# A change to a kernel

A Trainium2 kernel in Tile for eight cores. Each change is traced through the code before it is run; then its result is given, and at the end why.

## The inputs

From the reference program:

~~~python
D_MODEL = 2048
BATCH = 1
SEQ = 256
DEPTH = 2
GRID_W = 64
CTX_LEN = 256
HEAD_DIM = 128
H_A = 4
WIN_H = 8
WIN_W = 16
H_B = 8
KV_B = 2
H_C = 4
DC = HEAD_DIM // 2
Q_BLOCK = 128
ROPE_THETA = 10000.0
EPS = 1e-6
A_W = H_A * HEAD_DIM
B_QW = H_B * HEAD_DIM
B_KW = KV_B * HEAD_DIM
C_W = H_C * HEAD_DIM
GATE_W = 3 * D_MODEL
SPLITS = (A_W, A_W, A_W, A_W, B_QW, B_KW, B_KW, B_QW, C_W, C_W, C_W, C_W, GATE_W)
N_IN = sum(SPLITS)
kernel_name = "hybrid_natten_gqa_diffattn_prefix_dit"
_drawn_inputs = setup_float32
def setup_float32(seed: int = 0) -> dict:
    key = jax.random.key(0)
    ks = jax.random.split(key, 24)
    f32 = jnp.float32
    sd = D_MODEL ** -0.5
    def nrm(k, shape, s):
        return jax.random.normal(k, shape, f32) * s
    return {
        "x": nrm(ks[0], (BATCH, SEQ, D_MODEL), 1.0),
        "c": nrm(ks[1], (BATCH, D_MODEL), 1.0),
        "ctx": nrm(ks[2], (BATCH, CTX_LEN, D_MODEL), 1.0),
        "c_ctx": nrm(ks[3], (D_MODEL,), 1.0),
        "norm_w": 1.0 + nrm(ks[4], (DEPTH, D_MODEL), 0.02),
        "w_ada": nrm(ks[5], (DEPTH, D_MODEL, 3 * D_MODEL), 0.5 * sd),
        "b_ada": nrm(ks[6], (DEPTH, 3 * D_MODEL), 0.01),
        "w_in": nrm(ks[7], (DEPTH, D_MODEL, N_IN), sd),
        "b_gate": nrm(ks[8], (DEPTH, GATE_W), 0.01),
        "rpb": nrm(ks[9], (DEPTH, H_A, 2 * WIN_H - 1, 2 * WIN_W - 1), 0.02),
        "q_norm_w": 1.0 + nrm(ks[10], (DEPTH, HEAD_DIM), 0.02),
        "k_norm_w": 1.0 + nrm(ks[11], (DEPTH, HEAD_DIM), 0.02),
        "lam_q1": nrm(ks[12], (DEPTH, DC), 0.1),
        "lam_k1": nrm(ks[13], (DEPTH, DC), 0.1),
        "lam_q2": nrm(ks[14], (DEPTH, DC), 0.1),
        "lam_k2": nrm(ks[15], (DEPTH, DC), 0.1),
        "subln_w": 1.0 + nrm(ks[16], (DEPTH, HEAD_DIM), 0.02),
        "w_bo_a": nrm(ks[17], (DEPTH, A_W, D_MODEL), A_W ** -0.5),
        "w_bo_b": nrm(ks[18], (DEPTH, B_QW, D_MODEL), B_QW ** -0.5),
        "w_bo_c": nrm(ks[19], (DEPTH, C_W, D_MODEL), C_W ** -0.5),
        "w_out": nrm(ks[20], (DEPTH, D_MODEL, D_MODEL), sd),
        "final_norm_w": 1.0 + nrm(ks[21], (D_MODEL,), 0.02),
    }
def setup_float32(seed=0):
    import zlib
    import numpy as np
    out = dict(_drawn_inputs(seed))
    spreads = {}
    factors = {'norm_w': 8.0,
     'b_ada': 8.0,
     'b_gate': 8.0,
     'rpb': 8.0,
     'q_norm_w': 8.0,
     'k_norm_w': 8.0,
     'lam_q1': 7.184,
     'lam_k1': 5.605,
     'lam_q2': 6.353,
     'lam_k2': 8.0,
     'subln_w': 8.0,
     'final_norm_w': 2.763}
    for name, (base, spread) in spreads.items():
        noise = np.random.default_rng([zlib.crc32(name.encode()), seed]).standard_normal(out[name].shape)
        drawn = base * np.exp(spread * noise) if base else spread * noise
        out[name] = __import__('jax').numpy.asarray(drawn.astype(out[name].dtype))
    for name, factor in factors.items():
        out[name] = (out[name] * factor).astype(out[name].dtype)
    return out
def setup_inputs():
    return {k: jnp.asarray(v).astype(jnp.bfloat16) for k, v in setup_float32(0).items()}
~~~

## The kernel

This version passes the check below. Parts that the changes do not touch are left out, as marked.

~~~python
import math
import numpy as np
import concourse.bass as bass
import concourse.tile as tile
from concourse import mybir
BF = mybir.dt.bfloat16
F16 = mybir.dt.float16
F32 = mybir.dt.float32
I32 = mybir.dt.int32
AF = mybir.ActivationFunctionType
OP = mybir.AluOpType
AX = mybir.AxisListType
GROUP = [list(range(8))]
EPS = 1e-6
# ... lines 15 to 17 left out
def _tables():
# ... lines 19 to 37 left out
    for p in range(8):
# ... lines 39 to 42 left out
        lo = np.arange(128) < 64
# ... lines 44 to 58 left out
def _body(tc, ins, outs, es):
# ... lines 60 to 62 left out
    V, S, G, T, SP = nc.vector, nc.scalar, nc.gpsimd, nc.tensor, nc.sync
    pid = SP.partition_id()
    grp = SP.snap(pid // 4)
# ... lines 66 to 71 left out
    wp = es.enter_context(tc.sbuf_pool(name="wp", bufs=1))
    ap_ = es.enter_context(tc.sbuf_pool(name="act", bufs=1))
    tp = es.enter_context(tc.sbuf_pool(name="tmp", bufs=2))
# ... lines 75 to 77 left out
    def acc(n=512):
        return pacc.tile([128, n], F32, tag="acc", name="acc")
    def ptile(dt=F32, n=512):
        return ptr.tile([128, n], dt, tag="tr", name="tr")
    def after(inst, dep, why):
        tc.add_manual_dep(inst.ins, dep.ins.name, mybir.DependencyInfo(
            mybir.DependencyClass.Sync, mybir.DependencyReason.DATA), reason=why)
    chain = []
    IN_FLIGHT = 3.4
    def wdma(dst, src, paced=True, dep=None):
        n = 1
        for d in src.shape:
            n *= d
        cost = max(0.36, n * 2 / 333e3 * (2 if src.shape[-1] < 256 else 1))
        i = SP.dma_start(out=dst, in_=src)
        if dep is not None:
            after(i, dep, "order")
        if paced:
            tot = 0.0
            for prev, c in reversed(chain):
                if tot >= IN_FLIGHT:
                    after(i, prev, "pace")
                    break
                tot += c
        chain.append((i, cost))
        return i
# ... lines 104 to 109 left out
    G.affine_select(out=ident, in_=ident, pattern=[[1, 128]], compare_op=OP.is_equal, fill=0.0, base=0, channel_multiplier=-1)
# ... lines 111 to 116 left out
    def load_ada(l, parts, paced, first=False):
        src = w_ada[l].rearrange("(k p) n -> p k n", p=128)
        for j in parts:
            for h in range(2):
                t = (wp.tile([128, 8, 256], BF, name="ada", tag="wg%d_%d" % (j, h)) if first
                     else ap_.tile([128, 8, 256], BF, name="ada", tag="adas%d" % h))
                wdma(t[:], src[:, 8 * h:8 * h + 8, bass.ds(pid * 256 + 2048 * j, 256)], paced)
                ada_w[l, j, h] = t
    xT = ap_.tile([128, 2, 512], F32, name="xT")
# ... lines 126 to 144 left out
    def rsqrt(dst, v, n, between=None):
        yi = tp.tile([128, n], I32, tag="rsq_i%d" % n, name="yi")
        y = tp.tile([128, n], F32, tag="rsq_y%d" % n, name="y")
        t = tp.tile([128, n], F32, tag="rsq_t%d" % n, name="t")
        V.tensor_scalar(yi[:], v.bitcast(I32), 1, None, op0=OP.logical_shift_right)
        V.tensor_scalar(y[:].bitcast(I32), yi[:], -1.0, float(0x5F1FFFF9), op0=OP.mult, op1=OP.add)
        c0 = 0.703952253
        for it, (a, b) in enumerate(((-c0, c0 * 2.38924456), (-0.5, 1.5))):
            V.tensor_tensor(t[:], y[:], y[:], op=OP.mult)
            if between:
                between()
            V.scalar_tensor_tensor(t[:], t[:], a, v, op0=OP.mult, op1=OP.mult)
            if between:
                between()
            V.scalar_tensor_tensor(dst if it else y[:], t[:], b, y[:], op0=OP.add, op1=OP.mult)
    def allgather(dst, src, *, pattern="R p f -> S p R f"):
        with tc.collective(replica_groups=GROUP, shared_outs=[dst], sems=1) as cc:
            (recv,) = cc.sems
            inc = cc.remote_dma_broadcast_einops(dst, src, remote_sem=recv, repeat=pattern)
            cc.wait_inc(recv, inc, acquire=[dst])
    def interleave(filler, steps, ratio=1.0):
        due = 0.0
        for _ in steps:
# ... lines 168 to 171 left out
    def drain_gen(g):
        for _ in g:
            pass
# ... lines 175 to 183 left out
    for i in range(2):
        cs = csilu[:, 16 * i:16 * i + 16]
# ... lines 186 to 188 left out
    def ada_cols(l, js):
        for j in js:
            pt = ptile(F32, 16)
            for b in range(2):
                for k in range(16):
                    T.matmul(pt[:, 4 * b:4 * b + 4], ada_w[l, j, k // 8][:, k % 8, b * 128:(b + 1) * 128], cvec[:, k, :],
                             start=k == 0, stop=k == 15)
            o = cp.tile([128, 2, 2], F32, name="ada_%d_%d" % (l, j))
            V.tensor_reduce(o[:], pt[:, 0:8].rearrange("p (b i h) -> p b i h", b=2, i=2), axis=AX.X, op=OP.add)
            bia = vec1[:, 0:28].rearrange("p (b n) -> p b n", b=2)[:, :, 3 * l + j:3 * l + j + 1].to_broadcast([128, 2, 2])
            V.tensor_tensor(o[:], o[:], bia, op=OP.add)
            ada_out[l, j] = o
            yield
    def amul(dst, l):
        nw = vec1[:, 0:28].rearrange("p (b n) -> p b n", b=2)[:, :, 12 + l:13 + l].to_broadcast([128, 2, 2])
        return V.scalar_tensor_tensor(dst.rearrange("p (b i) -> p b i", b=2), ada_out[l, 1][:], 1.0, nw,
                                      op0=OP.add, op1=OP.mult)
# ... lines 206 to 208 left out
    rb0 = [ap_.tile([128, 256], F32, name="rb0_%d" % i, tag="sz%d" % i) for i in range(2)]
    def bcast_cols(cols):
        n = cols.shape[1]
        ps = ptile(F32, 256)
        for i in range(n):
            dgt = tp.tile([128, 128], F32, tag="dgt", name="dgt", bufs=4)
            V.tensor_scalar(dgt[:], ident, cols[:, i:i + 1], None, op0=OP.mult)
            T.matmul(ps[:, i * 128:(i + 1) * 128], ones_f[:], dgt[:], start=True, stop=True)
        return ps
    def own_T():
        for b in range(2):
            pt = ptile(BF, 512)
            for t in range(4):
                T.transpose(pt[:, t * 128:(t + 1) * 128], xown[:, t, b * 128:(b + 1) * 128], identb[:])
            V.tensor_copy(xT[:, b, :], pt[:])
    own_T()
    for t in range(4):
        jk = tp.tile([128, 256], BF, tag="w1k", name="jk", bufs=4)
        S.activation(jk[:], xown[:, t, :], AF.Square, accum_out=ss0[:, t:t + 1])
    allgather(sall0[:], ss0[:])
    tot0 = tp.tile([128, 4], F32, tag="tot", name="tot0")
    V.tensor_reduce(tot0[:], sall0[:].rearrange("p r f -> p f r"), axis=AX.X, op=OP.add)
    V.tensor_scalar(tot0[:], tot0[:], 1.0 / 2048, EPS, op0=OP.mult, op1=OP.add)
    rsqrt(rstd0[:], tot0[:], 4)
    def row0(s):
        V.tensor_copy(rb0[s][:], bcast_cols(rstd0[:, 2 * s:2 * s + 2])[:, 0:256])
    row0(0)
    p1 = ptile(BF, 32)
    for b in range(2):
        T.transpose(p1[:, 14 * b:14 * b + 14], rows1[:, 128 * b:128 * b + 128], identb[0:14, 0:14])
    T.transpose(p1[:, 28:30], rows2[:], identb[0:2, 0:2])
    vec1 = cp.tile([128, 30], F32, name="vec1")
    V.tensor_copy(vec1[:], p1[:, 0:30])
    bgh = cp.tile([128, 2, 6], F32, name="bgh")
    V.tensor_scalar(bgh[:], vec1[:, 0:28].rearrange("p (b n) -> p b n", b=2)[:, :, 6:12], 0.5, None, op0=OP.mult)
    drain_gen(ada_cols(0, (1, 0)))
    a0 = cp.tile([128, 4], F32, name="a0")
    c_done = amul(a0[:], 0)
    w_qkv, w_z, w_g, w_bo, w_o = {}, {}, {}, {}, {}
    NCH = [(0, 2), (2, 4), (4, 6), (6, 10), (10, 13), (13, 16)]
    chunk_of = {k: i for i, (a, b) in enumerate(NCH) for k in range(a, b)}
# ... lines 250 to 265 stand in the diff
            w_z[h] = wp.tile([128, 8, 256], BF, name="wz", tag="wz%d" % h)
            for i, o in enumerate([pid * 128 + grp * 4096 + 1536, 3584 + pid * 128]):
                wdma(w_z[h][:, :, i * 128:(i + 1) * 128], src[:, 8 * h:8 * h + 8, bass.ds(o, 128)])
    def load_g(l, js, dep=None):
        src = w_in[l].rearrange("(k p) n -> p k n", p=128)
        for j in js:
            for h in range(2):
                w_g[j, h] = wp.tile([128, 8, 256], BF, name="wg", tag="wg%d_%d" % (j, h))
                wdma(w_g[j, h][:], src[:, 8 * h:8 * h + 8, bass.ds(6656 + 2048 * j + pid * 256, 256)], dep=dep)
    def load_o(l):
        col = bass.ds(pid * 256, 256)
        def kp(n):
            return ins[n][l].rearrange("(k p) n -> p k n", p=128)[:, :, col]
        for h in range(2):
            w_bo[h] = wp.tile([128, 8, 256], BF, name="wbo", tag="wbo%d" % h)
            w_o[h] = wp.tile([128, 8, 256], BF, name="wo", tag="wo%d" % h)
        wdma(w_bo[0][:, 0:4, :], kp("w_bo_a"))
        wdma(w_bo[0][:, 4:8, :], kp("w_bo_c"))
# ... lines 284 to 301 stand in the diff
        for b in range(2):
            last = V.scalar_tensor_tensor(hown[s][:, 1, b, :], t32[b][:], sh[b], hown[s][:, 0, b, :],
                                          op0=OP.add, op1=OP.subtract)
        hh, hl = (h[s][:].rearrange("p (r b) t -> p r b t", b=2) for h in (h_hi, h_lo))
        mv = [(hh[:, :, b, :], hown[s][:, 0, b, :]) for b in range(2)]
        mv.append((hl.rearrange("p r b t -> p r (b t)"), hown[s][:, 1].rearrange("p b t -> p (b t)")))
        with tc.collective(replica_groups=GROUP, shared_outs=[h_hi[s][:], h_lo[s][:]], sems=3) as cc:
            inc = [cc.remote_dma_broadcast_einops(d, x, remote_sem=cc.sems[i], repeat="R p f -> S p R f")
                   for i, (d, x) in enumerate(mv)]
            for i, (d, x) in enumerate(mv):
                cc.wait_inc(cc.sems[i], inc[i], acquire=[d])
        return last
    lo_done = own_h(0)
    row0(1)
    load_qkv(0, (3,), dep=lo_done, parts=QK)
    load_qkv(0, (4, 5), parts=QK)
    scl = cp.tile([128, 8], F32, name="scl")
    wdma(scl[:], d_sc[bass.ds(pid, 1), :, :].rearrange("o p n -> (o p) n"))
    m1, m2, f_c, f_a = (scl[:, i:i + 1] for i in range(4))
    qkw = cp.tile([128, 2, 2, 128], BF, name="qkw")
    for i, n in enumerate(("q_norm_w", "k_norm_w")):
        wdma(qkw[:, i], ins[n].rearrange("l d -> (l d)").unsqueeze(0).to_broadcast([128, 256]).rearrange("p (l d) -> p l d", l=2))
    lamt = cp.tile([128, 4, 2, 64], BF, name="lamt")
    for i, n in enumerate(("lam_q1", "lam_k1", "lam_q2", "lam_k2")):
# ... lines 326 to 386 stand in the diff
                if not isk:
                    S.copy(qT[:, h, 0, :], pt[:])
                    if hl:
                        V.tensor_tensor(qT[:, h, 1, :], pt[:], qT[:, h, 0, :], op=OP.subtract)
                else:
                    lst = [(0, m1), (1, m2)] if h == 0 else [(2, 128 ** -0.5)]
                    for i, sc in lst:
                        d = kT[:, i, 0, ko:ko + 256]
                        S.activation(d, pt[:], AF.Copy, scale=sc)
                        if hl:
                            V.scalar_tensor_tensor(kT[:, i, 1, ko:ko + 256], pt[:], sc, d, op0=OP.mult, op1=OP.subtract)
                yield
    def scores(l, s, qt, m, qT, kT, nk):
# ... lines 400 to 403 left out
        for i, (a, b) in enumerate(terms):
            T.matmul(ps[:, 0:nk], qT[:, h, a, qt * 128:(qt + 1) * 128], kT[:, m, b, 0:nk],
                     start=i == 0, stop=(i == len(terms) - 1) and not bia)
        if bia:
            T.matmul(ps[:, 256:512], identb[:], bias[l][:, qt, :], start=False, stop=True)
        return ps
    def softmax(ps, nk, tag):
        mx = tp.tile([128, 1], F32, tag="mx", name="mx", bufs=6)
        V.tensor_reduce(mx[:], ps[:, 0:nk], axis=AX.X, op=OP.max, negate=True)
        pe = tp.tile([128, 512], F16, tag="pe" + tag, name="pe")
        sm = tp.tile([128, 1], F32, tag="sm", name="sm", bufs=6)
        S.activation(pe[:, 0:nk], ps[:, 0:nk], AF.Exp, bias=mx[:], accum_out=sm[:])
        return pe, sm
    def recip(sm):
        r = tp.tile([128, 1], F32, tag="rs", name="rs", bufs=6)
        V.reciprocal(r[:], sm[:])
        return r
    def transpose_p(pn, nk, eng):
        pt = ptile(F16, 512)
        for j in range(nk // 128):
            T.transpose(pt[:, j * 128:(j + 1) * 128], pn[:, j * 128:(j + 1) * 128], identh[:])
        o = tp.tile([128, 512], F16, tag="pT", name="pT", bufs=3)
        if eng is S:
            S.copy(o[:, 0:nk], pt[:, 0:nk])
# ... lines 428 to 430 left out
    def attend(l, s, qt, qT, kT, vt, szt, omine, os=None):
# ... lines 432 to 440 left out
        rl = tp.tile([128, 1], F32, tag="rl", name="rl")
        V.tensor_tensor(rl[:], r2[:], neglam[l][:], op=OP.mult)
        V.tensor_scalar(pe2[:, 0:nk], pe2[:, 0:nk], rl[:], None, op0=OP.mult)
        pa = tp.tile([128, 512], F16, tag="pa", name="pa")
# ... lines 445 to 456 left out
        jk = tp.tile([128, 128], BF, tag="sqj", name="sqj")
# ... lines 458 to 476 left out
        T.transpose(pt[:], on[:], identh[:])
        V.scalar_tensor_tensor(omine[:, 0, os], pt[:], subw[l][:], szt[:, 0, qs], op0=OP.mult, op1=OP.mult)
    def both(a, b, lag=3):
        a, b = iter(a), iter(b)
        live = [True, True]
        n = 0
        while any(live):
            for i, g in enumerate((a, b)):
                if live[i] and (i == 0 or n >= lag or not live[0]):
                    try:
                        next(g)
                        yield
                    except StopIteration:
                        live[i] = False
            n += 1
    def silu_z(h, szt, g=8):
        for b in range(2):
            ps = acc()
            for k in range(16):
                T.matmul(ps[:, 0:256], w_z[k // 8][:, k % 8, b * 128:(b + 1) * 128], h(k), start=k == 0, stop=k == 15)
                if k % g == g - 1 and k < 15:
                    yield
            th = tp.tile([128, 256], F32, tag="w1k", name="zth", bufs=4)
            S.activation(th[:], ps[:, 0:256], AF.Tanh, scale=0.5)
            V.scalar_tensor_tensor(szt[:, b, :], th[:], 1.0, ps[:, 0:256], op0=OP.add, op1=OP.mult)
            yield
    def gate_blocks(l, todo, tg, g=8, hf=None):
        for j, b, s in todo:
            h = hf or (lambda k: h_hi[s][:, k, :])
            ps = acc()
            for k in range(16):
                T.matmul(ps[:, 0:256], w_g[j, k // 8][:, k % 8, b * 128:(b + 1) * 128], h(k), start=k == 0, stop=k == 15)
                if k % g == g - 1 and k < 15:
                    yield
            S.activation(tg[s][:, j, b, :], ps[:, 0:256], AF.Tanh, scale=0.5, bias=bgh[:, b, 3 * l + j:3 * l + j + 1])
            yield
    def merge_y(oall, tg, ymine, t0, n):
        for b in range(2):
            tmp = []
            for j, wi, feats in ((0, 0, [(r, 0, r) for r in range(4)]),
                                 (2, 0, [(4 + r, 0, 4 + r) for r in range(4)]),
                                 (1, 1, [(r, 1, r) for r in range(8)])):
                ps = acc()
                for i, (r, which, kk) in enumerate(feats):
                    T.matmul(ps[:, 0:n], w_bo[wi][:, kk, b * 128:(b + 1) * 128], oall[:, r, which, :],
                             start=i == 0, stop=i == len(feats) - 1)
                t = tp.tile([128, 256], F32, tag="w1k", name="ym", bufs=4)
                V.scalar_tensor_tensor(t[:, 0:n], tg[:, j, b, t0:t0 + n], 1.0, ps[:, 0:n], op0=OP.add, op1=OP.mult)
                tmp.append(t)
                if j == 2:
                    V.tensor_tensor(tmp[0][:, 0:n], tmp[0][:, 0:n], tmp[1][:, 0:n], op=OP.add)
            V.tensor_tensor(ymine[:, b, :], tmp[0][:, 0:n], tmp[2][:, 0:n], op=OP.add)
            yield
    def ag3(dst, src):
# ... lines 531 to 551 stand in the diff
    qT0 = [ap_.tile([128, 2, 2, 256], F16, name="qT0_%d" % s, tag="qT0_%d" % s) for s in range(2)]
    sz = [ap_.tile([128, 2, 256], F32, name="sz%d" % s, tag="sz%d" % s) for s in range(2)]
    tg = [ap_.tile([128, 3, 2, 256], F16, name="tg%d" % s) for s in range(2)]
    omine = [ap_.tile([128, 2, 256], F16, name="omine%d" % s, tag="om%d" % s) for s in range(2)]
    ymine = [ap_.tile([128, 2, 256], F16, name="ymine%d" % s, tag="ym%d" % s) for s in range(2)]
    tmc0 = ap_.tile([128, 2, 2, 2, 128], F32, name="tm0_0", tag="tmq0")
    load_z(0)
    load_ada(0, (2,), True)
    tab = cp.tile([128, 4, 2, 128], F32, name="tab")
    wdma(tab[:], d_tab[bass.ds(pid, 1), :, :].rearrange("o p (i t d) -> p (o i) t d", i=4, t=2))
    wmask = cp.tile([128, 256], BF, name="wmask")
    wdma(wmask[:], d_mask[bass.ds(pid, 1), :, :].rearrange("o p n -> (o p) n"))
    rp_s = nc.dram_tensor("rpb_scratch", [2, 7, 64, 128], BF)
    bias = [cp.tile([128, 2, 256], BF, name="bias%d" % l) for l in range(2)]
    pads = []
    for l in range(2):
        pad = cp.tile([7, 128], BF, name="pad%d" % l)
        V.memset(pad[:], 0.0)
        SP.dma_start(out=pad[:, 48:79], in_=ins["rpb"][l, bass.ds(hd, 1), 4:11, :].rearrange("o r c -> (o r) c"))
        pads.append(pad)
    load_g(0, (0,))
    for l in range(2):
        wdma(rp_s[l], pads[l][:].unsqueeze(1).to_broadcast([7, 64, 128]))
    load_g(0, (1,))
    for l in range(2):
        for qt in range(2):
            for r2 in range(2):
                r = 2 * qt + r2
                base = rp_s[l, 3 - r:7 - r]
                src = bass.AP(tensor=base.tensor, offset=base.offset + 63, ap=[[127, 64], [64 * 128, 4], [1, 64]])
                wdma(bias[l][64 * r2:64 * r2 + 64, qt, :].rearrange("p (j k) -> p j k", j=4), src)
    load_ada(1, (1,), True)
    load_g(0, (2,))
    fw = cp.tile([128, 256], BF, name="fw")
    load_o(0)
    load_ada(1, (0,), True)
    wdma(fw[:], ins["final_norm_w"][bass.ds(pid * 256, 256)].unsqueeze(0).to_broadcast([128, 256]))
    neglam, subw = [], []
    exl = [None, None]
    def lam_a():
        for l in range(2):
            pr = tp.tile([128, 2, 64], F32, tag="lamp", name="lamp", bufs=1)
            V.tensor_tensor(pr[:], lamt[:, 0::2, l, :], lamt[:, 1::2, l, :], op=OP.mult)
            sm = tp.tile([128, 2], F32, tag="lams", name="lams")
            V.tensor_reduce(sm[:], pr[:], axis=AX.X, op=OP.add)
            exl[l] = tp.tile([128, 2], F32, tag="lame", name="lame")
            S.activation(exl[l][:], sm[:], AF.Exp)
    def lam_b():
        for l in range(2):
            neglam.append(cp.tile([128, 1], F32, name="neglam%d" % l))
            subw.append(cp.tile([128, 1], F32, name="subw%d" % l))
        li = [0.8 - 0.6 * math.exp(-0.3 * l) for l in range(2)]
        for l in range(2):
            V.tensor_tensor(neglam[l][:], exl[l][:, 1:2], exl[l][:, 0:1], op=OP.subtract)
        for l in range(2):
            V.tensor_scalar(subw[l][:], vec1[:, 28 + l:29 + l], 0.5 * (1 - li[l]), f_c, op0=OP.mult, op1=OP.mult)
        for l in range(2):
            V.tensor_scalar(neglam[l][:], neglam[l][:], -li[l], f_c, op0=OP.add, op1=OP.mult)
# ... lines 610 to 621 stand in the diff
    ad = [ada_cols(0, (2,)), ada_cols(1, (1,)), ada_cols(1, (0,)), ada_cols(1, (2,))]
    def fill_c():
# ... lines 624 to 635 stand in the diff
            next(px, None)
            yield
        drain_gen(ad.pop(0))
# ... lines 639 to 644 stand in the diff
        yield from heads_T(0, tmc0, qT0[0], kT0, 0)
        yield from both(attend(0, 0, 0, qT0[0], kT0, v0, sz[0], omine[0]),
                        attend(0, 0, 1, qT0[0], kT0, v0, sz[0], omine[0]))
    oall = [ap_.tile([128, 8, 2, 256], F16, name="oall%d" % s, tag="ex%d" % s) for s in range(2)]
    qT0x = ap_.tile([128, 2, 2, 256], F16, name="qT0x", tag="qT0_1")
    yall = [ap_.tile([128, 8, 2, 256], F16, name="yall%d" % s, tag="ex%d" % (2 + s)) for s in range(2)]
    g0 = cp.tile([128, 2, 2], F32, name="g0h")
    a1 = cp.tile([128, 4], F32, name="a1")
    hmine = [ap_.tile([128, 2, 256], F16, name="hmine0", tag="hm0")]
    h1x = ap_.tile([128, 2, 16, 128], F16, name="h1x", tag="hhi1")
    hmx = [ap_.tile([128, 2, 128], F16, name="hmx%d" % i, tag="hm1" if i else "hmx") for i in range(2)]
    sqx = [ap_.tile([128, 2, 128], BF, name="sqx%d" % i, tag="om%d" % i) for i in range(2)]
    smx = [cp.tile([128, 1], F32, name="smx%d" % i) for i in range(2)]
# ... lines 658 to 662 left out
    def x_steps(l, tmx, qT, kT, v):
        yield from heads_T(l, tmx, qT, kT, 256)
        yield from both(attend(l, 1, 0, qT, kT, v, sz[1], omine[1]),
                        attend(l, 1, 1, qT, kT, v, sz[1], omine[1]))
    def rstd_of(every, rs):
        tot = tp.tile([128, 2], F32, tag="tot", name="tot")
        V.tensor_reduce(tot[:], every[:].rearrange("p r f -> p f r"), axis=AX.X, op=OP.add)
        V.tensor_scalar(tot[:], tot[:], 1.0 / 2048, EPS, op0=OP.mult, op1=OP.add)
        rsqrt(rs[:], tot[:], 2)
    sqs = {}
    def res_out(s):
        sq = sqs[s] = ap_.tile([128, 2, 256], BF, tag="ym%d" % s, name="sqx")
        for b in range(2):
            ps = acc()
            for k in range(16):
                T.matmul(ps[:, 0:256], w_o[k // 8][:, k % 8, b * 128:(b + 1) * 128], yall[s][:, k // 2, k % 2, :],
# ... lines 679 to 681 left out
            xs = xT[:, b, 256 * s:256 * s + 256]
            V.scalar_tensor_tensor(xs, ps[:, 0:256], g0[:, b, 1 - s:2 - s], xs, op0=OP.mult, op1=OP.add)
            S.activation(sq[:, b, :], xs, AF.Square)
            yield
    def stats_out(s):
        pss = ptile(F32, 16)
        for tt in range(2):
            for b in range(2):
                T.matmul(pss[:, tt:tt + 1], sqs[s][:, b, tt * 128:(tt + 1) * 128], ones_b[:], start=b == 0, stop=b == 1)
        V.tensor_copy(smine[s][:], pss[:, 0:2])
        allgather(sall[s][:], smine[s][:])
    h_sent = {}
    def send_h(s):
        rb = bcast_cols(rst[s][:])
        for b in range(2):
            hx = tp.tile([128, 256], F32, tag="w1k", name="hx", bufs=4)
            c_ = 2 * b + 1 - s
            V.scalar_tensor_tensor(hx[:], xT[:, b, 256 * s:256 * s + 256], a1[:, c_:c_ + 1], rb[:, 0:256],
                                   op0=OP.mult, op1=OP.mult)
            S.activation(hmine[s][:, b, :], hx[:], AF.Identity, bias=ada_out[1, 0][:, b, 1 - s:2 - s])
        allgather(h_hi[s][:].rearrange("p (r b) t -> p r (b t)", b=2), hmine[s][:].rearrange("p b t -> p (b t)"))
    def send_hx(tt):
        rb = bcast_cols(rsx[tt][:])
        for b in range(2):
            hx = tp.tile([128, 256], F32, tag="w1k", name="hx", bufs=4)
            V.scalar_tensor_tensor(hx[:, 0:128], xT[:, b, 256 + 128 * tt:384 + 128 * tt], a1[:, 2 * b:2 * b + 1], rb[:, 0:128],
                                   op0=OP.mult, op1=OP.mult)
            last = S.activation(hmx[tt][:, b, :], hx[:, 0:128], AF.Identity, bias=ada_out[1, 0][:, b, 0:1])
# ... lines 710 to 721 left out
    def stats_x(tt):
        pss = ptile(F32, 16)
        for b in range(2):
            T.matmul(pss[:, 0:1], sqx[tt][:, b, :], ones_b[:], start=b == 0, stop=b == 1)
        V.tensor_copy(smx[tt][:], pss[:, 0:1])
        allgather(sax[tt][:], smx[tt][:])
    def rstd_x(tt):
        tot = tp.tile([128, 1], F32, tag="tot1", name="tot")
        V.tensor_reduce(tot[:], sax[tt][:].rearrange("p r f -> p f r"), axis=AX.X, op=OP.add)
        V.tensor_scalar(tot[:], tot[:], 1.0 / 2048, EPS, op0=OP.mult, op1=OP.add)
        rsqrt(rsx[tt][:], tot[:], 1)
    def fill_x():
        for u, _ in enumerate(gate_blocks(0, [(j, b, 0) for j in range(3) for b in range(2)], tg)):
            if u == 3:
                drain_gen(ad.pop(0))
                amul(a1[:], 1)
            yield
        yield from merge_y(oall[0], tg[0], ymine[0], 0, 256)
        ag3(yall[0][:], ymine[0][:])
        yield from gate_blocks(0, [(0, 0, 1), (0, 1, 1), (1, 0, 1)], tg)
        V.tensor_scalar(g0[:], ada_out[0, 2][:], 0.5, None, op0=OP.mult)
        yield from res_out(0)
        for u, _ in enumerate(gate_blocks(0, [(1, 1, 1), (2, 0, 1), (2, 1, 1)], tg)):
# ... lines 745 to 751 left out
    def fill_all():
        yield from fill_c()
# ... lines 754 to 756 left out
        yield from fill_x()
    def steps_c():
        yield from c_steps()
        ag3(oall[0][:], omine[0][:])
    fa = fill_all()
    for _ in range(5):
        next(fa)
    interleave(fa, steps_c())
    interleave(fa, x_steps(0, tmx0, qT0x, kT0, v0), 1.25)
    ag3(oall[1][:], omine[1][:])
    drain_gen(fa)
    drain_gen(ad.pop(0))
    gb = ap_.tile([128, 256], F32, name="gb")
    gps = bcast_cols(ada_out[1, 2][:, :, 0])
    V.tensor_scalar(gb[:], gps[:], 0.5, None, op0=OP.mult)
    drain_gen(merge_y(oall[1], tg[1], ymine[1], 0, 256))
    ag3(yall[1][:], ymine[1][:])
    xres = ap_.tile([128, 2, 256], F32, name="xres", tag="qT0_0")
    kT1 = ap_.tile([128, 3, 1, 512], F16, name="kT1", tag="kT0")
    qT1 = ap_.tile([128, 2, 1, 256], F16, name="qT1", tag="qT0_1")
    v1 = [ap_.tile([128, 2, 256], F16, name="v1_%d" % s, tag="v%d" % s) for s in range(2)]
    tmc = ap_.tile([128, 2, 1, 2, 128], F16, name="tmc", tag="tmq0")
    tmx = ap_.tile([128, 2, 2, 2, 128], F16, name="tmx", tag="tmq1")
# ... lines 780 to 793 stand in the diff
    stats_x(0)
    out_x(1)
    rstd_x(0)
    kv_c(1, range(4, 9))
    stats_x(1)
    send_hx(0)
    kv_c(1, range(9, 16))
    rstd_x(1)
# ... lines 802 to 815 stand in the diff
        for tt in range(2):
            pt = ptile(F32, 256)
            for b in range(2):
                T.transpose(pt[:, b * 128:(b + 1) * 128], xT[:, b, 256 + tt * 128:256 + tt * 128 + 128], ident)
            S.copy(xres[:, tt, :], pt[:])
        yield from silu_z(hx_at, sz[1], 4)
        yield from gate_blocks(1, [(j, b, 1) for j in range(3) for b in range(2)], tg, 4, hx_at)
    oq = [ap_.tile([128, 2, 128], F16, name="oq%d" % i, tag="om%d" % i) for i in range(2)]
    oaq = [ap_.tile([128, 8, 2, 128], F16, name="oaq%d" % i, tag="ex%d" % i) for i in range(2)]
    def tile1(qt):
# ... lines 826 to 833 stand in the diff
    interleave(f1, steps1(), 1.5)
    drain_gen(f1)
    yq = [ap_.tile([128, 2, 128], F16, name="yq%d" % i, tag="hm%d" % i) for i in range(2)]
    yaq = [ap_.tile([128, 8, 2, 128], F16, name="yaq%d" % i, tag="ex%d" % (2 + i)) for i in range(2)]
    fall = [ap_.tile([128, 8, 256], F16, name="fall%d" % i, tag="hhi%d" % i) for i in range(2)]
    for i in range(2):
        drain_gen(merge_y(oaq[i], tg[1], yq[i], i * 128, 128))
        ag3(yaq[i][:], yq[i][:])
    fin = ap_.tile([128, 2, 256], F16, name="fin", tag="ym0")
    xf = ap_.tile([128, 2, 256], F32, name="xf", tag="sz0")
    fss = [cp.tile([128, 1], F32, name="fss%d" % i) for i in range(2)]
    fsa = [cp.tile([128, 8, 1], F32, name="fsa%d" % i) for i in range(2)]
    rsf = cp.tile([128, 2], F32, name="rsf")
    def last_out(tt):
        ps = acc(256)
        for k in range(16):
            T.matmul(ps[:, 0:256], yaq[tt][:, k // 2, k % 2, :], w_o[k // 8][:, k % 8, :], start=k == 0, stop=k == 15)
        V.tensor_tensor(xf[:, tt, :], ps[:, 0:256], gb[:], op=OP.mult)
        yield
        V.tensor_tensor(xf[:, tt, :], xf[:, tt, :], xres[:, tt, :], op=OP.add)
        jf = tp.tile([128, 256], F32, name="jf", tag="w1k", bufs=4)
        S.activation(jf[:], xf[:, tt, :], AF.Square, accum_out=fss[tt][:])
        yield
        V.tensor_tensor(fin[:, tt, :], xf[:, tt, :], fw[:], op=OP.mult)
        with tc.collective(replica_groups=GROUP, shared_outs=[fall[tt][:], fsa[tt][:]], sems=2) as cc:
            inc = [cc.remote_dma_broadcast_einops(d, x, remote_sem=cc.sems[i], repeat="R p f -> S p R f")
                   for i, (d, x) in enumerate(((fsa[tt][:], fss[tt][:]), (fall[tt][:], fin[:, tt, :])))]
            for i, d in enumerate((fsa[tt][:], fall[tt][:])):
                cc.wait_inc(cc.sems[i], inc[i], acquire=[d])
        yield
    def last_scale(tt, between=None):
        tot = tp.tile([128, 1], F32, tag="totf", name="totf")
        V.tensor_reduce(tot[:], fsa[tt][:].rearrange("p r f -> p f r"), axis=AX.X, op=OP.add)
        V.tensor_scalar(tot[:], tot[:], 1.0 / 2048, EPS, op0=OP.mult, op1=OP.add)
        rsqrt(rsf[:, tt:tt + 1], tot[:], 1, between)
        ot = ap_.tile([128, 8, 256], BF, name="ot%d" % tt, tag="adas%d" % tt)
        V.tensor_scalar(ot[:, 0:6], fall[tt][:, 0:6], rsf[:, tt:tt + 1], None, op0=OP.mult)
        S.activation(ot[:, 6:8], fall[tt][:, 6:8], AF.Copy, scale=rsf[:, tt:tt + 1])
        for q, a, b in ((SP, 0, 6), (S, 6, 8)):
            q.dma_start(out=out[0, tt * 128:(tt + 1) * 128, a * 256:b * 256], in_=ot[:, a:b].rearrange("p r n -> p (r n)"))
    drain_gen(last_out(0))
    lo1 = last_out(1)
    last_scale(0, lambda: next(lo1, None))
    drain_gen(lo1)
    last_scale(1)
~~~

## The check

Each version is built for the chip and then run in the instruction-level simulator with its race detector on. The run must end, and the outputs must be finite and agree with the reference within bounds. A version can fail by a data race, a semaphore race, a deadlock, NaN or inf, wrong values, a read of memory that it has not written, or a refusal by the build. The simulator fills memory that was never written with NaN and refuses most reads of bytes that still belong to an earlier tile. Tile gives a tile its slot at its first write; tiles of one tag take their slots in the order in which the code first writes them, while other ready work may be reordered; a deadlock over slots is found when the kernel is built. The race detector takes semaphore waits and drains, with what follows from them, as order. Queue order serves between TensorE's matmuls and transposes, except in the row-tile case below; on another engine it does not order a compute instruction's write after an earlier compute instruction's read, whatever the distance. It also counts as data races, when nothing orders them, two engines on one PSUM bank and 32-partition quadrant, reads included; two matmuls from different row tiles of one tiling mode into one bank and quadrant; and two Pool instructions in which different Q7 cores both read or both write the same 16 partitions, the cores being counted from each operand's start partition. A wait on an engine's compute instruction covers its earlier compute instructions. Most reads of SBUF or PSUM bytes last written under another tensor's name are refused, padding included.

## Change 1, to the kernel above

~~~diff
--- before.py
+++ after.py
@@ -250,16 +250,17 @@
     def wq(k, a, b):
         i = chunk_of[k]
         return w_qkv[i][:, k - NCH[i][0], a:b]
+    COLS = (0, 128, 256, 384, 416, 448, 576)
     def load_qkv(l, chunks, dep=None, parts=(0, 1, 2, 3, 4, 5)):
         src = w_in[l].rearrange("(k p) n -> p k n", p=128)
         base = pid * 128 + grp * 4096
-        offs = [base, 2048 + pid * 128, base + 512, 3072 + grp * 128, base + 1024, 3328 + grp * 128]
+        offs = [base, 2048 + pid * 128, base + 512, 3072 + pid * 32, 3328 + pid * 32, base + 1024]
         for i in chunks:
             a, b = NCH[i]
             if 0 in parts:
-                w_qkv[i] = wp.tile([128, b - a, 768], BF, name="wqkv", tag="wqkv%d" % i)
+                w_qkv[i] = wp.tile([128, b - a, 576], BF, name="wqkv", tag="wqkv%d" % i)
             for g in parts:
-                wdma(w_qkv[i][:, :, g * 128:(g + 1) * 128], src[:, a:b, bass.ds(offs[g], 128)], dep=dep)
+                wdma(w_qkv[i][:, :, COLS[g]:COLS[g + 1]], src[:, a:b, bass.ds(offs[g], COLS[g + 1] - COLS[g])], dep=dep)
     def load_z(l):
         src = w_in[l].rearrange("(k p) n -> p k n", p=128)
         for h in range(2):
@@ -284,18 +285,20 @@
         wdma(w_bo[1][:], kp("w_bo_b"))
         for h in range(2):
             wdma(w_o[h][:], kp("w_out")[:, 8 * h:8 * h + 8, :])
-    QK, VV = (0, 1, 2, 3), (4, 5)
+    QK, VV = (0, 1, 2, 3, 4), (5,)
     load_qkv(0, (0, 1, 2), parts=QK)
     h_hi = [ap_.tile([128, 16, 256], F16, name="hhi%d" % s, tag="hhi%d" % s) for s in range(2)]
     h_lo = [ap_.tile([128, 16, 256], F16, name="hlo%d" % s, tag="ex%d" % (2 + s)) for s in range(2)]
     hown = [ap_.tile([128, 2, 2, 256], F16, name="hown%d" % s, tag="tmq%d" % s) for s in range(2)]
-    def own_h(s):
+    def own_h(s, dep=None):
         t32 = []
         for b in range(2):
             c_ = 2 * b + 1 - s
             t32.append(tp.tile([128, 256], F32, tag="w1k", name="t32", bufs=4))
-            V.scalar_tensor_tensor(t32[b][:], xT[:, b, 256 * s:256 * s + 256], a0[:, c_:c_ + 1], rb0[s][:],
-                                   op0=OP.mult, op1=OP.mult)
+            i = V.scalar_tensor_tensor(t32[b][:], xT[:, b, 256 * s:256 * s + 256], a0[:, c_:c_ + 1], rb0[s][:],
+                                       op0=OP.mult, op1=OP.mult)
+            if dep is not None:
+                after(i, dep, "order")
         sh = [ada_out[0, 0][:, b, 1 - s:2 - s] for b in range(2)]
         for b in range(2):
             S.activation(hown[s][:, 0, b, :], t32[b][:], AF.Identity, bias=sh[b])
@@ -326,61 +329,99 @@
         wdma(lamt[:, i], ins[n].rearrange("l d -> (l d)").unsqueeze(0).to_broadcast([128, 128]).rearrange("p (l d) -> p l d", l=2))
     load_qkv(0, range(6), parts=VV)
     def prep(l, s, pss, tmaj, has_q=True, tts=(0, 1)):
-        nq = 2 if has_q else 1
-        n = len(tts) * nq
-        srcs = [p.rearrange("p (q h d) -> p q h d", q=nq, h=2) for p in pss]
-        ss = tp.tile([128, 4], F32, tag="sqs", name="sqs")
-        for i in range(len(tts)):
-            for q in range(nq):
-                jk = tp.tile([128, 128], BF, tag="sqj", name="sqj")
-                S.activation(jk[:], srcs[i][:, q, 1, :], AF.Square, accum_out=ss[:, i * nq + q:i * nq + q + 1])
+        n = len(tts)
+        srcs = [p.rearrange("p (q h d) -> p q h d", q=2, h=2) if has_q else p.rearrange("p (q h d) -> p q h d", q=1, h=1)
+                for p in pss]
         if s == 0:
             for i, tt in enumerate(tts):
-                S.copy(tmaj[:, tt, 0:nq, 0, :], srcs[i][:, :, 0, :])
-        yield
-        v = tp.tile([128, 4], F32, tag="sqv", name="sqv")
+                S.copy(tmaj[:, tt, 0:(2 if has_q else 1), 0, :], srcs[i][:, :, 0, :])
+        if not has_q:
+            return
+        ss = tp.tile([128, 2], F32, tag="sqs", name="sqs")
+        for i in range(n):
+            jk = tp.tile([128, 128], BF, tag="sqj", name="sqj")
+            S.activation(jk[:], srcs[i][:, 0, 1, :], AF.Square, accum_out=ss[:, i:i + 1])
+        yield
+        v = tp.tile([128, 2], F32, tag="sqv", name="sqv")
         V.tensor_scalar(v[:, 0:n], ss[:, 0:n], 1.0 / 128, EPS, op0=OP.mult, op1=OP.add)
-        rs = tp.tile([128, 4], F32, tag="sqr", name="sqr")
+        rs = tp.tile([128, 2], F32, tag="sqr", name="sqr")
         rsqrt(rs[:, 0:n], v[:, 0:n], n)
         yield
         for i, tt in enumerate(tts):
             src, dst = srcs[i], tmaj[:, tt]
             if s == 0:
-                for q in range(nq):
-                    V.scalar_tensor_tensor(dst[:, q, 1, :], src[:, q, 1, :], rs[:, i * nq + q:i * nq + q + 1],
-                                           qkw[:, q + 2 - nq, l, :], op0=OP.mult, op1=OP.mult)
+                V.scalar_tensor_tensor(dst[:, 0, 1, :], src[:, 0, 1, :], rs[:, i:i + 1], qkw[:, 0, l, :],
+                                       op0=OP.mult, op1=OP.mult)
                 continue
             cs = tab[:, :, tt, :]
-            qb = tp.tile([128, 2, 128], F32, tag="w1k", name="qb", bufs=4)
-            for q in range(2):
-                V.scalar_tensor_tensor(qb[:, q, :], src[:, q, 1, :], rs[:, 2 * i + q:2 * i + q + 1], qkw[:, q, l, :],
-                                       op0=OP.mult, op1=OP.mult)
-            t1 = tp.tile([128, 2, 2, 128], F32, tag="rt1", name="rt1", bufs=1)
-            t2 = tp.tile([128, 2, 2, 128], F32, tag="rt2", name="rt2", bufs=1)
+            qb = tp.tile([128, 128], F32, tag="w1k", name="qb", bufs=4)
+            V.scalar_tensor_tensor(qb[:], src[:, 0, 1, :], rs[:, i:i + 1], qkw[:, 0, l, :], op0=OP.mult, op1=OP.mult)
+            t1 = tp.tile([128, 3, 128], F32, tag="rt1", name="rt1", bufs=1)
+            t2 = tp.tile([128, 3, 128], F32, tag="rt2", name="rt2", bufs=1)
+            for a in range(2):
+                G.tensor_tensor(t2[:, 2, 64 * a:64 * a + 64], qb[:, 64 * (1 - a):64 * (1 - a) + 64],
+                                cs[:, 3, 64 * a:64 * a + 64], op=OP.mult)
             ca = cs[:, 0, :].unsqueeze(1).to_broadcast([128, 2, 128])
-            cb = cs[:, 2, :].unsqueeze(1).to_broadcast([128, 2, 128])
-            for a in range(2):
-                sb_ = cs[:, 3, 64 * a:64 * a + 64].unsqueeze(1).to_broadcast([128, 2, 64])
-                G.tensor_tensor(t2[:, :, 1, 64 * a:64 * a + 64], qb[:, :, 64 * (1 - a):64 * (1 - a) + 64], sb_, op=OP.mult)
-            V.tensor_tensor(t1[:, :, 0, :], src[:, :, 0, :], ca, op=OP.mult)
+            V.tensor_tensor(t1[:, 0:2, :], src[:, :, 0, :], ca, op=OP.mult)
             yield
             for a in range(2):
                 sc_ = cs[:, 1, :].rearrange("p (m a j) -> p m a j", m=2, a=2)[:, :, a, :]
                 for q in range(2):
                     xi = src[:, q, 0, :].rearrange("p (m a j) -> p m a j", m=2, a=2)[:, :, 1 - a, :]
-                    xo = t2[:, q, 0, :].rearrange("p (m a j) -> p m a j", m=2, a=2)[:, :, a, :]
+                    xo = t2[:, q, :].rearrange("p (m a j) -> p m a j", m=2, a=2)[:, :, a, :]
                     V.tensor_tensor(xo, xi, sc_, op=OP.mult)
-            V.tensor_tensor(t1[:, :, 1, :], qb[:], cb, op=OP.mult)
-            V.tensor_tensor(dst, t1[:], t2[:], op=OP.add)
-            yield
+            V.tensor_tensor(t1[:, 2, :], qb[:], cs[:, 2, :], op=OP.mult)
+            V.tensor_tensor(dst[:, :, 0, :], t1[:, 0:2, :], t2[:, 0:2, :], op=OP.add)
+            V.tensor_tensor(dst[:, 0, 1, :], t1[:, 2, :], t2[:, 2, :], op=OP.add)
+            yield
+    def send_kv(pss):
+        km = tp.tile([128, 2, 64], F32, tag="km", name="km", bufs=1)
+        for tt in range(2):
+            S.copy(km[:, tt, :], pss[tt])
+        ka = ap_.tile([128, 8, 2, 64], F32, tag="kva", name="kva")
+        allgather(ka[:].rearrange("p r t c -> p r (t c)"), km[:].rearrange("p t c -> p (t c)"))
+        return ka
+    def prep_kb(l, s, ka, tmaj, v, kq):
+        lo, hi = (ka[:, 4 * g:4 * g + 4].rearrange("p r t c -> p t r c") for g in range(2))
+        tm = tp.tile([128, 2, 4, 64], F32, tag="rt1", name="ktm", bufs=1)
+        V.tensor_scalar(tm[:], lo, f_a, None, op0=OP.mult)
+        kb = tp.tile([128, 2, 128], F32, tag="w1k", name="kb", bufs=4)
+        V.scalar_tensor_tensor(kb[:].rearrange("p t (r c) -> p t r c", r=4), hi[:, :, :, 0:32], f_c, tm[:, :, :, 0:32],
+                               op0=OP.mult, op1=OP.add)
+        V.scalar_tensor_tensor(v[:, :, 128:256].rearrange("p t (r c) -> p t r c", r=4), hi[:, :, :, 32:64], f_c,
+                               tm[:, :, :, 32:64], op0=OP.mult, op1=OP.add)
+        ss = tp.tile([128, 2], F32, tag="sqs", name="sqs")
+        for tt in range(2):
+            jk = tp.tile([128, 128], BF, tag="sqj", name="sqj")
+            S.activation(jk[:], kb[:, tt, :], AF.Square, accum_out=ss[:, tt:tt + 1])
+        yield
+        vv = tp.tile([128, 2], F32, tag="sqv", name="sqv")
+        V.tensor_scalar(vv[:], ss[:], 1.0 / 128, EPS, op0=OP.mult, op1=OP.add)
+        rs = tp.tile([128, 2], F32, tag="sqr", name="sqr")
+        rsqrt(rs[:], vv[:], 2)
+        yield
+        dst = tmaj[:, :, kq, 1, :]
+        kn = dst if s == 0 else tp.tile([128, 2, 128], F32, tag="w1k", name="kn", bufs=4)[:]
+        for tt in range(2):
+            V.scalar_tensor_tensor(kn[:, tt, :], kb[:, tt, :], rs[:, tt:tt + 1], qkw[:, 1, l, :], op0=OP.mult, op1=OP.mult)
+        if s == 0:
+            return
+        t1 = tp.tile([128, 2, 128], F32, tag="rt1", name="kt1", bufs=1)
+        t2 = tp.tile([128, 2, 128], F32, tag="rt2", name="kt2", bufs=1)
+        for a in range(2):
+            V.tensor_tensor(t2[:, :, 64 * a:64 * a + 64], kn[:, :, 64 * (1 - a):64 * (1 - a) + 64],
+                            tab[:, 3, :, 64 * a:64 * a + 64], op=OP.mult)
+        yield
+        V.tensor_tensor(t1[:], kn, tab[:, 2], op=OP.mult)
+        V.tensor_tensor(dst, t1[:], t2[:], op=OP.add)
     def heads_T(l, tmaj, qT, kT, ko, has_q=True):
         hl = l == 0
         dt = F32 if hl else F16
         idn = ident if hl else identh[:]
         nq = 2 if has_q else 1
-        for q in range(nq):
-            isk = q == nq - 1
-            for h in range(2):
+        for h in range(2):
+            for q in range(nq):
+                isk = q == nq - 1
                 pt = ptile(dt, 256)
                 for tt in range(2):
                     T.transpose(pt[:, tt * 128:(tt + 1) * 128], tmaj[:, tt, q, h, :], idn)
@@ -531,21 +572,22 @@
         allgather(dst.rearrange("p r a t -> p r (a t)"), src.rearrange("p a t -> p (a t)"))
     def qk_ctx_units(s, pq, head):
         order = [(k, 0) for k in list(range(0, head, 2)) + list(range(1, head, 2))] + [(k, 1) for k in range(head)]
-        order += [(k, i) for k in range(head, 16) for i in range(2)]
+        order += [(k, i) for k in range(head, 16) for i in ((0, 1) if k < 15 else (1, 0))]
         for n, (k, i) in enumerate(order):
+            w = 416 if i else 448
             for tt in range(2):
-                T.matmul(pq[tt][:], (h_hi, h_lo)[i][s][:, k, tt * 128:(tt + 1) * 128], wq(k, 0, 512),
-                         start=n == 0, stop=n == 31)
+                last = T.matmul(pq[tt][:, 0:w], (h_hi, h_lo)[i][s][:, k, tt * 128:(tt + 1) * 128], wq(k, 0, w),
+                                start=n == 0, stop=n == 31)
             if n % 2:
-                yield
+                yield last
     def v_units(h, v):
         for tt in range(2):
-            pvv = acc(256)
+            pvv = acc(128)
             for k in range(16):
-                T.matmul(pvv[:, 0:256], h(k, tt), wq(k, 512, 768), start=k == 0, stop=k == 15)
+                T.matmul(pvv[:, 0:128], h(k, tt), wq(k, 448, 576), start=k == 0, stop=k == 15)
                 if k % 8 == 7 and k < 15:
                     yield
-            S.copy(v[:, tt, :], pvv[:, 0:256])
+            S.copy(v[:, tt, 0:128], pvv[:, 0:128])
             yield
     kT0 = ap_.tile([128, 3, 2, 512], F16, name="kT0", tag="kT0")
     v0 = [ap_.tile([128, 2, 256], F16, name="v0_%d" % s, tag="v%d" % s) for s in range(2)]
@@ -610,12 +652,14 @@
         for l in range(2):
             V.scalar_tensor_tensor(subw[l][:], f_a, 0.5, subw[l][:], op0=OP.mult, op1=OP.add)
     pqc = [acc(), acc()]
-    for u, _ in enumerate(qk_ctx_units(0, pqc, 4)):
-        if u == 12:
+    for u, mm in enumerate(qk_ctx_units(0, pqc, 4)):
+        if u == 9:
             lam_a()
-        if u == 14:
+        if u == 11:
             lam_b()
-    own_h(1)
+        if u == 13:
+            own_h(1, mm)
+    kac = send_kv([p[:, 384:448] for p in pqc])
     drain_gen(prep(0, 0, [p[:] for p in pqc], tmc0))
     drain_gen(v_units(lambda k, tt: h_hi[0][:, k, tt * 128:(tt + 1) * 128], v0[0]))
     tmx0 = ap_.tile([128, 2, 2, 2, 128], F32, name="tm0_1", tag="tmq1")
@@ -624,12 +668,16 @@
         zc = silu_z(lambda k: h_hi[0][:, k, :], sz[0])
         pqx = [acc(), acc()]
         for u, _ in enumerate(qk_ctx_units(1, pqx, 8)):
+            if u == 1:
+                kc = prep_kb(0, 0, kac, tmc0, v0[0], 1)
+                drain_gen(kc)
             yield
             if u in (5, 6, 7, 8):
                 next(zc)
                 yield
             if u == 9:
                 drain_gen(ad.pop(0))
+        kax = send_kv([p[:, 384:448] for p in pqx])
         px = prep(0, 1, [p[:] for p in pqx], tmx0)
         next(px)
         for _ in v_units(lambda k, tt: h_hi[1][:, k, tt * 128:(tt + 1) * 128], v0[1]):
@@ -639,6 +687,8 @@
         for u, _ in enumerate(silu_z(lambda k: h_hi[1][:, k, :], sz[1])):
             if u == 0:
                 drain_gen(px)
+                kx = prep_kb(0, 1, kax, tmx0, v0[1], 1)
+            next(kx, None)
             V.scalar_tensor_tensor(bias[u // 2][:, u % 2, :], bias[u // 2][:, u % 2, :], f_a, wmask[:], op0=OP.mult, op1=OP.add)
             yield
     def c_steps():
@@ -780,14 +830,14 @@
     pc = [acc(), acc()]
     def kv_c(tt, ks):
         for k in ks:
-            T.matmul(pc[tt][:], h_hi[0][:, k, tt * 128:(tt + 1) * 128], wq(k, 256, 768), start=k == 0, stop=k == 15)
+            T.matmul(pc[tt][:, 0:320], h_hi[0][:, k, tt * 128:(tt + 1) * 128], wq(k, 256, 576), start=k == 0, stop=k == 15)
         if k == 15:
-            S.copy(v1[0][:, tt, :], pc[tt][:, 256:512])
+            S.copy(v1[0][:, tt, 0:128], pc[tt][:, 192:320])
     def qk_x(tt):
         pq = acc()
         for k in range(16):
-            T.matmul(pq[:], h1x[:, tt, k, :], wq(k, 0, 512), start=k == 0, stop=k == 15)
-        return prep(1, 1, [pq[:]], tmx, tts=(tt,))
+            T.matmul(pq[:, 0:448], h1x[:, tt, k, :], wq(k, 0, 448), start=k == 0, stop=k == 15)
+        return prep(1, 1, [pq[:]], tmx, tts=(tt,)), pq
     kv_c(0, range(16))
     out_x(0)
     kv_c(1, range(0, 4))
@@ -802,14 +852,13 @@
     h_last = send_hx(1)
     load_g(1, range(3), dep=h_last)
     load_o(1)
-    pc_ = prep(1, 0, [p[:, 0:256] for p in pc], tmc, has_q=False)
-    next(pc_)
-    px = qk_x(0)
-    drain_gen(pc_)
+    drain_gen(prep(1, 0, [p[:, 0:128] for p in pc], tmc, has_q=False))
+    kac = send_kv([p[:, 128:192] for p in pc])
+    px, pq0 = qk_x(0)
     drain_gen(px)
-    px = qk_x(1)
+    px, pq1 = qk_x(1)
+    kax = send_kv([pq0[:, 384:448], pq1[:, 384:448]])
     drain_gen(px)
-    drain_gen(heads_T(1, tmc, None, kT1, 0, has_q=False))
     hx_at = lambda k: h1x[:, :, k, :]
     def fill1():
         yield from v_units(lambda k, tt: h1x[:, tt, k, :], v1[1])
@@ -826,8 +875,27 @@
         yield from attend(1, 1, qt, qT1, kT1, v1, sz[1], oq[qt], slice(0, 128))
         ag3(oaq[qt][:], oq[qt][:])
     def steps1():
-        yield from heads_T(1, tmx, qT1, kT1, 256)
-        yield from both(tile1(0), tile1(1), 5)
+        hc = heads_T(1, tmc, None, kT1, 0, has_q=False)
+        hx = heads_T(1, tmx, qT1, kT1, 256)
+        next(hc)
+        yield
+        for _ in range(2):
+            next(hx)
+            yield
+        drain_gen(prep_kb(1, 0, kac, tmc, v1[0], 0))
+        yield
+        next(hx)
+        kx = prep_kb(1, 1, kax, tmx, v1[1], 1)
+        ta, tb = tile1(0), tile1(1)
+        next(ta)
+        next(kx)
+        yield
+        drain_gen(hc)
+        drain_gen(kx)
+        yield
+        drain_gen(hx)
+        yield
+        yield from both(ta, tb, 4)
     f1 = fill1()
     for _ in range(6):
         next(f1)
~~~

### Trace

1. The hunks in order.
- `load_qkv`: `COLS`, offsets and part order change; `wqkv` tiles shrink from 768 to 576 columns; K and V of the B branch become 32 columns per core.
- `QK, VV`: part 4 joins `QK`. `own_h` takes an optional dependency.
- `prep`: handles K only for h=0. New `send_kv` and `prep_kb`, with tags `km` (tp, 1 slot) and `kva` (act, 1 slot). `heads_T` now loops h outside q.
- `qk_ctx_units`: widths 448 and 416, last pair swapped, yields its matmul. `v_units`: 128 columns.
- First context loop: `lam_a`, `lam_b` and `own_h(1, mm)` move earlier; `send_kv` is added.
- `fill_c`: `prep_kb` at u=1, and a second one paced by `silu_z`.
- Layer 1: `kv_c` is 320 wide, `qk_x` returns its PSUM tile, two `send_kv` are added, and `steps1` is reordered.

2. Weight columns. `COLS` gives A/C q 0:128, B q 128:256, A/C k 256:384, B k 384:416, B v 416:448, A/C v 448:576. B's k starts at 2048+1024=3072, so `3072 + pid * 32` gives cores 0–3 head 0 and cores 4–7 head 1; v follows at 3328. Core 7 ends at 3328, then 3584: in bounds. Part 0 still creates the tile, and part 5 arrives through `VV` before `v_units` reads 448:576. The loads fill all 576 columns.

3. PSUM accumulation in `qk_ctx_units`. n=0 is (0,0), width 448, `start`. Middle lo terms write 0:416, so v gets only hi terms, as the old v path did. Does the last matmul leave 416:448 without `stop`? For k=15 the order is (1, 0), so n=31 is (15,0), width 448. Closed. A `start` on each tile clears only its own bank; the accumulators are separate tiles. Columns 448:512 stay unwritten; `prep` rearranges all 512 but indexes 0:128, 256:384 and 128:256, and `send_kv` takes 384:448. No unwritten read.

4. `own_h(1, mm)` at u=13. `mm` is the second matmul of that pair, a dependency from TensorE to VectorE. `rb0[1]` comes from `row0(1)`, traced earlier; `hown[1]` and `h_lo[1]` are first uses there. The dependency does not close a cycle, since context matmuls read only `h_hi[0]`/`h_lo[0]`. The inner `i` is rebound, and later comprehensions bind their own.

5. `send_kv`. ScalarE copies 64 PSUM columns into `km[:, tt, :]`; both halves are written before the broadcast. The destination is `[128, 8, 128]`, the source `[128, 128]`, matching `R p f -> S p R f`. `ka` has 8·2·64·4 = 4096 bytes per partition, `km` 512; `wqkv` saves 16·192·2 = 6144. `rt1` was 2048 bytes and its largest tile is still `tm` at 2·4·64·4 = 2048. Space does not grow.

6. Head selection. `lo` is ranks 0–3 (head 0), `hi` ranks 4–7. The result is `lo*f_a + hi*f_c`; `subw` uses the same two flags for the two groups, and the old `grp * 128` chose the same head. Channels 0:32 of four ranks form the 128 features in r order. Values agree.

7. Legality in `prep_kb`. `tm`'s `tensor_scalar` and the two `scalar_tensor_tensor` have f32 SBUF inputs at partition 0, so no quadrant mismatch. Is the shape legal? `hi[:, :, :, 0:32]` has steps t 64, r 128, c 1, three free dimensions that do not merge; `tm[:, :, :, 0:32]` merges to two and the outputs merge too. The Trainium skill says an operand has step/num pairs beside a separate channel count, and names `s3s3d3_tt` as three 3-D patterns without immediates; it gives no layout for `scalar_tensor_tensor`. All earlier such calls printed use at most two free dimensions. This stays an open risk of refusal, not a shown fault.

8. Layer 0 order. `kac` is gathered before `fill_c`; at u=1 `prep_kb(0, 0, ...)` is drained, writing `tmc0[:, :, 1, 1]` and `v0[0][:, :, 128:256]`. Five `next(fa)` run before `c_steps`, so these writes precede `heads_T` in the code. `kax` then reuses the `kva` slot after `kac`'s readers. The x side: `silu_z` yields four times, so `next(kx, None)` runs four times; `prep_kb` with s=1 has three yields, and the fourth call does the final add into `tmx0`. Complete before `x_steps` reads k for h=1.

9. Rotary for k. `t2` halves use `kn`'s other half times `tab[:, 3]`; `t1` uses `tab[:, 2]`; both cover both tt, like q with `cs[:, 3]` and `cs[:, 2]`. In `prep`, `t2[:, 0:2]` is filled by VectorE and `t2[:, 2]` by GpSimd before the adds. GpSimd reads only SBUF.

10. Layer 1 widths. `wq(k, 256, 576)` is 320 columns: k 0:128, B k/v 128:192, v 192:320. The copies use exactly these. `prep` with `has_q=False` returns before any yield; `drain_gen` still executes its copy to `tmc[:, tt, 0:1, 0]`.

11. The `kva` slot in layer 1. `kax = send_kv(...)` is traced before `prep_kb(1, 0, kac, ...)` reads the earlier tile, with one slot. Is this a cycle? The second gather's write waits for those reads. They need `kac`, `rt1`, `w1k`, `tmc` and `v1[0]`. `rt1` is freed by `px`, which reads `pq1`, `qkw`, `tab`, not `kax`. The copies into the second `km` wait for the first broadcast. No dependency runs from the second gather to the `kac` readers, so ready work can go ahead. The printed loads with tag `adas%d` have the same form: j=0 is traced before the readers of j=1. No cycle shown.

12. `steps1`. `next(hc)` does context k for h=0; two `next(hx)` do q and k for h=0. `prep_kb(1, 0)` fills `tmc[:, :, 0, 1]`; the third `next(hx)` transposes q for h=1, already written by `prep`. `next(ta)` runs with only `kT1[:, 0:2]` written; `attend`'s first lines are left out, so which map it reads first is unseen. Its later printed part uses `pe2` and `r2`, a pair of maps. After `next(kx)`, `drain_gen(hc)`, `drain_gen(kx)` and `drain_gen(hx)` fill index 2, each after its `tmaj` write. With s=1, `drain_gen(kx)` reaches the final add before `drain_gen(hx)`.

13. Neighbours. Four `w1k` slots serve `kb`, `kn` and `th`; `kb` dies when `kn` is written, so at most three are needed. `pq0` stays live across `qk_x(1)`, after both `pc` tiles are released by copies. VectorE and ScalarE reads of one accumulator bank are ordered by Tile. The collectives name `ka` in `shared_outs` and acquire it, as the others do.

14. Weighing. Columns, flags, counts of `next` and slots close. The riskiest new access is the second gather into the single `kva` slot, closed by the lack of any read of `kax` before `drain_gen(prep_kb(1, 0, kac, tmc, v1[0], 0))`. What remains is the three-dimensional `hi` operand of `scalar_tensor_tensor` and `next(ta)`. The forecast is a pass, with a build refusal as the main alternative.

Verdict before the run: it passes the check (chance of passing: 63 in 100).

### Result

The version was refused by the build.

~~~text
AssertionError: scalar_tensor_tensor: in0 lowers to [[1024, 128], [64, 2], [128, 4], [1, 32]], which has 3 free dimensions of more than one element; the compiler back end takes at most two besides the partition dimension (contiguous dimensions merge: slice or rearrange the operand so that they do, or issue one scalar_tensor_tensor per outer index) (the compiler back end: "ScalarTensorTensor instruction requires 2D or 3D inputs")
~~~

## Trying a fix

Step 7 found it: `hi[:, :, :, 0:32]` is the message's `in0`, `[64, 2]` for token half, `[128, 4]` for rank and `[1, 32]` for channel. The `32:64` call for `v` repeats the slip. One call per `tt` leaves both calls two free dimensions.

~~~diff
--- before.py
+++ after.py
@@ -387,8 +387,9 @@
         V.tensor_scalar(tm[:], lo, f_a, None, op0=OP.mult)
         kb = tp.tile([128, 2, 128], F32, tag="w1k", name="kb", bufs=4)
-        V.scalar_tensor_tensor(kb[:].rearrange("p t (r c) -> p t r c", r=4), hi[:, :, :, 0:32], f_c, tm[:, :, :, 0:32],
-                               op0=OP.mult, op1=OP.add)
-        V.scalar_tensor_tensor(v[:, :, 128:256].rearrange("p t (r c) -> p t r c", r=4), hi[:, :, :, 32:64], f_c,
-                               tm[:, :, :, 32:64], op0=OP.mult, op1=OP.add)
+        for tt in range(2):
+            V.scalar_tensor_tensor(kb[:, tt, :].rearrange("p (r c) -> p r c", r=4), hi[:, tt, :, 0:32], f_c,
+                                   tm[:, tt, :, 0:32], op0=OP.mult, op1=OP.add)
+            V.scalar_tensor_tensor(v[:, tt, 128:256].rearrange("p (r c) -> p r c", r=4), hi[:, tt, :, 32:64], f_c,
+                                   tm[:, tt, :, 32:64], op0=OP.mult, op1=OP.add)
         ss = tp.tile([128, 2], F32, tag="sqs", name="sqs")
         for tt in range(2):
~~~

Each `hi` operand becomes rank by channel, 4 by 32, and each `tm` operand the same shape, so the two-dimension limit is met. The four calls write the same elements with the same arithmetic, and no tile or byte is added. The refusal may have hidden a later fault: the second gather into the single `kva` slot, traced before the first one's readers, or the left-out start of `attend`. A pass is more likely than not. Chance of passing: 74 in 100.

The patched version deadlocked.

~~~text
concourse.bass_interp.DeadlockException: Deadlock detected!
Tile kva_2259 (needed by I-2260, InstRemoteDMABroadcastHostgenTriggerAnt from kernel.py::161) is waiting for a slot of tag 'kva' (without tag= or offset=, a tile's tag is its name) of pool 'act' (bufs=1); all of that tag's slots are held by kva_2186.
If the tiles on a line above must be live at the same time, raise bufs= for their tag or give some of them another tag.
Core 0, ins I-2261, InstRegisterAlu from kernel.py::161 deadlocked waiting for instruction I-2260, InstRemoteDMABroadcastHostgenTriggerAnt from kernel.py::161 to start in instruction I-2261
Core 0, ins I-2262, InstRemoteDMABroadcastHostgenTriggerAnt from kernel.py::163 deadlocked waiting for instruction I-2260, InstRemoteDMABroadcastHostgenTriggerAnt from kernel.py::161 to complete in instruction I-2262
[cut]
~~~

### A second try, on top of the first

The run shows that the first cause and patch were right; that refusal had hidden this deadlock. The first lines name a broadcast at `kernel.py::161`, I-2260, whose tile `kva_2259` waits while `kva_2186` holds the only slot. The later lines, cut at the end, wait on I-2260. Layer 1 fits: `kax = send_kv(...)` is traced before `prep_kb(1, 0, kac, ...)` reads the first tile. Those readers write `ktm` in the one `rt1` slot, after the second `px`, whose `t2[:, 2]` is a GpSimd product traced after the blocked broadcast. That product likely sits behind it, against step 11. Layer 0 traces its readers first. The second tile needs room freed earlier. Tag `adas1` holds 8*256*2 = 4096 bytes, equal to 8*2*64*4; its printed readers in `ada_cols` come before `gb`, and `ot1` comes later.

~~~diff
--- before.py
+++ after.py
@@ -375,9 +375,9 @@
             V.tensor_tensor(dst[:, 0, 1, :], t1[:, 2, :], t2[:, 2, :], op=OP.add)
             yield
-    def send_kv(pss):
+    def send_kv(pss, tag="kva"):
         km = tp.tile([128, 2, 64], F32, tag="km", name="km", bufs=1)
         for tt in range(2):
             S.copy(km[:, tt, :], pss[tt])
-        ka = ap_.tile([128, 8, 2, 64], F32, tag="kva", name="kva")
+        ka = ap_.tile([128, 8, 2, 64], F32, tag=tag, name="kva")
         allgather(ka[:].rearrange("p r t c -> p r (t c)"), km[:].rearrange("p t c -> p (t c)"))
         return ka
@@ -859,5 +859,5 @@
     drain_gen(px)
     px, pq1 = qk_x(1)
-    kax = send_kv([pq0[:, 384:448], pq1[:, 384:448]])
+    kax = send_kv([pq0[:, 384:448], pq1[:, 384:448]], "adas1")
     drain_gen(px)
     hx_at = lambda k: h1x[:, :, k, :]
~~~

For its slot, the second layer 1 gather now waits for readers traced before it, and both gathered tiles can be live until `prep_kb` reads them. Space is unchanged, since the borrowed tag already has 4096 bytes. The single `km` slot has its broadcast traced before the next copies. Risk remains in a left-out use of `adas1`, in the accumulator and `tr` slots during `steps1`, and in the unseen start of `attend`. Chance of passing: 77 in 100.

The patched version passed the check.

The pass confirms that the patched version builds, ends and agrees with the reference; it was not run on a chip. It does not prove the route through `rt1` and the GpSimd product, which the try calls likely. The separate tag cures the fault and keeps both gathers early. The second gather now waits for the last `adas1` readers, and `ot1` for its own. The load of `ada_w[1, 2, h]`, which `ada_cols(1, (2,))` reads, stands in a left-out line. That no left-out line uses `adas1` in a way that conflicts with the borrowed tile was guessed, so the choice of tag rests on lines that are not printed. Tracing that gather after `prep_kb(1, 0, kac, ...)` is another place to mend, untested.

## Why change 1 failed

Two rules decide the case. The first comes from the build's message: a `scalar_tensor_tensor` operand may keep at most two free dimensions of more than one element, after contiguous ones merge. The printed calls before the change stayed within two. The added `tensor_scalar` was not what was refused: it stands before the named call, and its three-dimensional `lo` was accepted, as the later run with that line unchanged shows.

The second concerns slots. A tile of a one-slot tag gets its slot at its first write, after the last use of the tile that holds it, so that use may not depend on work that stays behind the waiting write. In layer 1 the second gather is traced before the first tile's readers. The second run shows that they did not free the slot, and the last run that a separate tag is enough. Before the change there was no `kva` tile and no gather of K and V, so nothing of this kind could wait.

On a chip. The build refuses this version, so no program exists and nothing reaches a chip.

The trace in hindsight. Step 7 found the operand and its dimensions correctly, "three free dimensions that do not merge", and then closed it as "an open risk of refusal, not a shown fault". Step 14 kept it as the main alternative yet forecast a pass. What went unchecked was whether this instruction takes three free dimensions. The Trainium skill's page on DVE scalar operands calls `s3s3d3_tt` "three 3-D patterns", and step 7 rightly noted that this does not settle `scalar_tensor_tensor`. The limit had to be known from the builder. The evidence that step 7 itself listed, that no printed call of this instruction used more than two free dimensions, gave no support for a pass.

Step 11 asked the right question about the single `kva` slot and closed it wrongly with "No cycle shown"; the first try's run deadlocked there. The step followed data dependencies, and saw that `rt1` is freed by `px`, but not that `px` includes GpSimd products traced after the gather. Its comparison with the `adas%d` loads was weak, since those are plain DMAs issued from `nc.sync`, not collectives. Step 14 leaned on the same argument. The patched version, with a separate tag for the second layer 1 gather, passed.

To carry over. When a new `scalar_tensor_tensor` reads a rearranged and sliced view, write out each operand's step and count pairs, merge the contiguous ones, and count what remains: the builder takes at most two free dimensions. A sibling operand that merges says nothing about the one that does not. When a gather into a second tile of a one-slot tag is traced before the first tile's readers, check that nothing those readers need, through slots or an engine's queue as well as through data, stays behind the waiting gather. Where that cannot be shown, trace those readers first, or give the second tile a slot whose readers are already traced; the absence of a data dependency between the two is not enough.
